# A change to a kernel

A Trainium2 kernel in raw Bass. Each change is traced through the code before it is run; then its result is given, and at the end why.

## The inputs

From the reference program:

~~~python
D_MODEL = 1024
BATCH = 1
SEQ = 2048
DEPTH = 1
D_MIX = D_MODEL
D_RET = D_MIX // 2
D_POOL = D_MIX - D_RET
RET_HEADS = 8
RET_HEAD_DIM = D_RET // RET_HEADS
RET_CHUNK = 128
ROPE_BASE = 10000.0
POOL_WINDOWS = (2, 4, 8, 16)
POOL_GROUPS = len(POOL_WINDOWS)
POOL_GROUP_DIM = D_POOL // POOL_GROUPS
D_IN_PROJ = 4 * D_RET + D_POOL
N_EXPERTS = 32
TOP_K = 4
D_EXPERT = D_MODEL
SWIGLU_LIMIT = 7.0
SWIGLU_ALPHA = 1.702
PLE_DIM = 256
NORM_EPS = 1e-5
GN_EPS = 1e-5
D_MIX_2 = D_MODEL
ATTN_WIDTH = D_MIX_2 // 2
SSM_WIDTH = D_MIX_2 - ATTN_WIDTH
QK_NOPE_DIM = 128
QK_ROPE_DIM = 64
V_HEAD_DIM = 128
N_ATTN_HEADS = ATTN_WIDTH // V_HEAD_DIM
Q_RANK = D_MODEL // 4
KV_RANK = D_MODEL // 8
ROPE_THETA = 10000.0
Q_BLOCK = 128
SSM_GROUP_CH = 16
SSM_GROUPS = SSM_WIDTH // SSM_GROUP_CH
SSM_STATE = 64
DT_MIN = 1e-3
DT_MAX = 1e-1
EPS = 1e-6
SPLITS = (Q_RANK, KV_RANK, QK_ROPE_DIM, ATTN_WIDTH, SSM_WIDTH, SSM_WIDTH)
D_IN = sum(SPLITS)
_drawn_inputs = setup_inputs
def setup_inputs(seed=0):
    out = dict(first_inputs(seed))
    for name, value in second_inputs(seed + 1).items():
        if name != "x":
            out[name + "_2"] = value
    return out
def setup_inputs(seed=0):
    import zlib
    import numpy as np
    out = dict(_drawn_inputs(seed))
    spreads = {}
    factors = {'expert_b_gate_up': 4.244,
     'expert_b_down': 3.424,
     'norm_ple_w': 37.163,
     's5_lam_re_2': 200.0,
     'b_glu_2': 8.0,
     's5_lam_im_2': 30.176,
     's5_log_dt_2': 31.552,
     's5_b_re_2': 41.736,
     's5_b_im_2': 42.016,
     's5_c_re_2': 41.368,
     's5_c_im_2': 41.968}
    for name, (base, spread) in spreads.items():
        noise = np.random.default_rng([zlib.crc32(name.encode()), seed]).standard_normal(out[name].shape)
        drawn = base * np.exp(spread * noise) if base else spread * noise
        out[name] = __import__('jax').numpy.asarray(drawn.astype(out[name].dtype))
    for name, factor in factors.items():
        out[name] = (out[name] * factor).astype(out[name].dtype)
    return out
~~~

## The kernel

This version passes the check below. Parts that the changes do not touch are left out, as marked.

~~~python
from contextlib import ExitStack
import math
import numpy as np
import concourse.bass as bass
from concourse import mybir
F32 = mybir.dt.float32
I32 = mybir.dt.int32
U32 = mybir.dt.uint32
ALU = mybir.AluOpType
ACT = mybir.ActivationFunctionType
AX = mybir.AxisListType.X
P = 128
SEQ, D = 2048, 1024
TILES = SEQ // P
# ... lines 15 to 23 left out
ROPE_HALF = 32
INV_FREQ = [float(np.float32(10000.0 ** (-j / ROPE_HALF))) for j in range(ROPE_HALF)]
# ... lines 26 to 40 left out
    def link(self, ins):
        self.n += 1
        ins.then_inc(self.sem, 1)
        self.eng.wait_ge(self.sem, self.base + self.n)
def clear_semaphores(nc, s):
    with nc.Block() as block:
        @block.sync
        def _(sp):
            for signal in s.values():
                sp.sem_clear(signal)
def rsqrt(dve, ch, y, x, t, done=None):
# ... lines 52 to 56 left out
        last = dve.scalar_tensor_tensor(y, t, 1.5, y, ALU.add, ALU.mult)
# ... lines 58 to 77 left out
def mixer_phase(nc, I, S):
    with ExitStack() as ctx:
        sb = lambda name, shape, dt=F32: ctx.enter_context(nc.sbuf_tensor(name, shape, dt))
        pb = lambda name, w: ctx.enter_context(nc.psum_tensor(name, [P, w], F32))
# ... lines 82 to 99 left out
        ident = sb("ident", [P, P])
# ... lines 101 to 104 left out
        before = sb("before", [P, P])
# ... lines 106 to 116 left out
        freq = sb("freq", [P, ROPE_HALF])
# ... lines 118 to 126 left out
        squares = sb("squares", [P, D], mybir.dt.bfloat16)
# ... lines 128 to 200 left out
        def _(sp):
# ... lines 202 to 239 left out
            sp.dma_start(S["tok_list"].rearrange("(p n c) o -> p n (c o)", p=P, c=P),
                         zero_y[:, 0:P].bitcast(I32).unsqueeze(1).to_broadcast([P, E * CAP // (P * P), P])).then_inc(s["list_zeroed"], 16)
# ... lines 242 to 269 left out
            def zero_rows(t, q):
                sp.dma_start(unused[t][:, 2 * q:2 * q + 2, :],
                             zero_y[:, :].unsqueeze(1).to_broadcast([P, 2, BANK])).then_inc(s["y_zeroed"], 16)
# ... lines 273 to 307 left out
        def _(pool):
# ... lines 309 to 330 left out
            def body(t):
                pool.wait_ge(s["pos_done"], t + 1)
                pool.sem_inc(s["slots_seen"], 1)
# ... lines 334 to 342 left out
        def _(act):
            def norm_x(t, par):
                act.wait_ge(s["x_loaded"], t * 16 + 16)
                act.activation(squares[:, :], x_sb[:, par, :], ACT.Square, accum_out=ss1[:, :]).then_inc(s["sumsq1"], 1)
# ... lines 347 to 376 left out
            def weigh(t):
                act.wait_ge(s["mask_done"], t + 1)
                act.activation(ex[:, :], top4[:, :], ACT.Exp, bias=ntop[:, :],
                               accum_out=exsum[:, :]).then_inc(s["ex_done"], 1)
            def body(t, par, has_prev, has_next):
# ... lines 382 to 408 left out
                for n, done in enumerate(("h_half", "h_done")):
                    cols = slice(n * BANK, (n + 1) * BANK)
                    act.wait_ge(s[done], t + 1)
                    act.activation(squares[:, cols], h_sb[:, cols], ACT.Square,
                                   accum_out=ss2[:, n:n + 1]).then_inc(s["sumsq2"], 1)
# ... lines 414 to 428 left out
            act.activation(cos[:, :, :], ang[:, :, :], ACT.Sin, scale=0.5).then_inc(s["sines"], 1)
# ... lines 430 to 444 left out
        def _(dve):
# ... lines 446 to 461 left out
            def windows():
# ... lines 463 to 474 left out
                dve.sem_inc(s["dve_setup"], 1)
# ... lines 476 to 606 left out
            dve.wait_ge(s["sines"], 1)
# ... lines 608 to 665 left out
        def _(pe):
# ... lines 667 to 719 left out
            def body(t, has_prev, has_next, has_two):
# ... lines 721 to 730 left out
                for j in range(2 * PAIRS):
                    src = rot[:, 2 * j:2 * j + 2, :, :].rearrange("p h two f -> p h (two f)")
# ... lines 733 to 850 left out
        mm = pe.matmul(out, short(k), w_low(k), start=False, stop=(k == last))
    return mm
def expert_phase(nc, I, S):
    with ExitStack() as ctx:
        sb = lambda name, shape, dt=F32: ctx.enter_context(nc.sbuf_tensor(name, shape, dt))
        pb = lambda name, w: ctx.enter_context(nc.psum_tensor(name, [P, w], F32))
# ... lines 857 to 862 left out
        ident = sb("ident2", [P, P])
# ... lines 864 to 919 left out
        def _(sp):
# ... lines 921 to 936 left out
        def _(pool):
            ch = Chain(pool, s["pool_chain"])
            make_identity(pool, ch, ident[:, :], s["ident_ready"])
            def gather(slot, g, n):
# ... lines 941 to 944 left out
                pool.sem_inc(s["rows_free"], 1)
                pool.wait_ge(s["ids_in"], g * 32 + 32)
                pool.sem_inc(s["ids_seen"], 1)
# ... lines 948 to 950 left out
                pool.sem_inc(s["ids_free"], 1)
# ... lines 952 to 964 left out
        def _(act):
# ... lines 966 to 1069 left out
            act.sem_inc(s["y_stored"], 16)
# ... lines 1071 to 1081 left out
            act.sem_inc(s["y_seen"], 1)
        @block.vector
        def _(dve):
            ch = Chain(dve, s["dve_chain"])
            dve.sem_inc(s["gu_taken"], 1)
            dve.sem_inc(s["y_taken"], 1)
# ... lines 1088 to 1100 left out
            def gates(e, g, c, n=P):
# ... lines 1102 to 1115 left out
                dve.sem_inc(s["gu_taken"], 1)
# ... lines 1117 to 1120 left out
            def take_y(e, g, n=P):
                assert ch.n == (3 * GU_CHUNKS if n == P else EXPERT_LINKS - 1), ch.n
                if n == P:
                    dve.sem_inc(s["dve_chain"], EXPERT_LINKS - ch.n)
# ... lines 1125 to 1131 left out
            def first(i, g):
                dve.sem_inc(s["bf_zeroed"], 1)
# ... lines 1134 to 1168 left out
            def mid(i, t, g):
                dve.wait_ge(s["x_ready"], g * 2 + 2)
                dve.memset(x_bf[:, :, HALF:P], 0.0)
                dve.memset(a_bf[:, :, HALF:P], 0.0).then_inc(s["bf_zeroed"], 1)
                plain(i, g, HALF)
            def last(e, g, n):
                dve.sem_inc(s["bf_zeroed"], 1)
# ... lines 1176 to 1211 left out
        def _(pe):
# ... lines 1213 to 1222 left out
            def product(out, hl, bf, c, ks, g, n):
# ... lines 1224 to 1229 left out
                pe.wait_ge(s["bf_zeroed"], g + 1)
# ... lines 1231 to 1266 left out
            pe.sem_inc(s["xT_ps"], 1)
            pe.wait_ge(s["ident_ready"], 1)
# ... lines 1269 to 1272 left out
Q_RANK, KV_RANK, ROPE_D, ATTN_W, SSM_W = 256, 128, 64, 512, 512
Z_COLS = Q_RANK + KV_RANK + ROPE_D + ATTN_W + 2 * SSM_W
Z_KV, Z_KR, Z_GA = Q_RANK, Q_RANK + KV_RANK, Q_RANK + KV_RANK + ROPE_D
Z_U, Z_GS = Z_GA + ATTN_W, Z_GA + ATTN_W + SSM_W
# ... lines 1277 to 1280 left out
def inv_rms(dve, ch, y, total, t, count, eps, done=None):
# ... lines 1282 to 1284 left out
def combine_phase(nc, I, S):
    with ExitStack() as ctx:
        sb = lambda name, shape, dt=F32: ctx.enter_context(nc.sbuf_tensor(name, shape, dt))
        pb = lambda name, w: ctx.enter_context(nc.psum_tensor(name, [P, w], F32))
# ... lines 1289 to 1296 left out
        ident = sb("ident3", [P, P])
# ... lines 1298 to 1308 left out
        squares = sb("squares3", [P, D], mybir.dt.bfloat16)
# ... lines 1310 to 1312 left out
        G = pb("G3", 2 * BANK)
# ... lines 1314 to 1326 left out
        def _(sp):
# ... lines 1328 to 1366 left out
        def _(pool):
            ch = Chain(pool, s["pool_chain"])
            make_identity(pool, ch, ident[:, :], s["ident_ready"])
            def gather(t, par, has_prev):
                if has_prev:
                    pool.wait_ge(s["y_used"], t)
                    pool.sem_inc(s["y_seen"], 1)
                ch.link(pool.tensor_copy(slots[par][:, :], S["pos"][:, bass.ds(t * TOPK, TOPK)]))
                pool.sem_inc(s["y_seen"], 1)
# ... lines 1376 to 1379 left out
                pool.sem_inc(s["y_seen"], 1)
# ... lines 1381 to 1388 left out
        def _(act):
            def square_h(t, par):
                act.wait_ge(s["h2_done"], t + 1)
                act.activation(squares[:, :], h[:, par, :], ACT.Square, accum_out=ss_h[:, :]).then_inc(s["sumsq_h"], 1)
# ... lines 1393 to 1406 left out
            def gate(t):
# ... lines 1408 to 1410 left out
                act.activation(tanh[:, BANK:], G[:, BANK:], ACT.Tanh, scale=rstd_h[:, :]).then_inc(s["tanh_done"], 1)
            def square_3(t, par):
                act.wait_ge(s["h3_done"], t + 1)
                act.activation(squares[:, :], h[:, par, :], ACT.Square, accum_out=ss_3[:, :]).then_inc(s["sumsq_3"], 1)
            def square_2(t, par):
                act.wait_ge(s["x2_done"], t + 1)
                act.activation(squares[:, :], h[:, par, :], ACT.Square, accum_out=ss_2[:, :]).then_inc(s["sumsq_2"], 1)
# ... lines 1418 to 1471 left out
        def _(dve):
# ... lines 1473 to 1479 left out
            def add_rows(t, par):
# ... lines 1481 to 1488 left out
                dve.sem_inc(s["y_used"], 1)
                dve.sem_inc(s["h2_done"], 1)
# ... lines 1491 to 1546 left out
        def _(pe):
            pe.wait_ge(s["ident_ready"], 1)
# ... lines 1549 to 1614 left out
A_HEADS, NOPE, VD = 4, 128, 128
QH = NOPE + ROPE_D
A_SCALE = QH ** -0.5
# ... lines 1618 to 1620 left out
GS, GC, NS = 32, 16, 64
QS = GS // 2
DQ = 2 * QS
T = 8
CHUNKS = SEQ // T
CT = CHUNKS // P
SLOTS = T + 1
# ... lines 1628 to 1634 left out
    one = float(1 << 23)
# ... lines 1636 to 1650 left out
def first_of_attention(shared):
    at, views = 0, []
    for words in (2 * A_HEADS * QH, A_HEADS * (NOPE + VD), 2, 1, TILES, TILES * RANK, TILES * ROPE_D):
        views.append(shared[:, at:at + words])
        at += words
    w_uq, w_ukv, gain_q, gain_kv, pos_i, z_c, z_kr = views
    return (w_uq.rearrange("p (k h n) -> p k h n", k=2, h=A_HEADS), w_ukv.rearrange("p (h n) -> p h n", h=A_HEADS), gain_q, gain_kv,
            pos_i.bitcast(I32), z_c.rearrange("p (t d) -> p t d", t=TILES), z_kr.rearrange("p (t d) -> p t d", t=TILES))
def states_phase(nc, I, S):
    with ExitStack() as ctx:
        sb = lambda name, shape, dt=F32: ctx.enter_context(nc.sbuf_tensor(name, shape, dt))
        sem = lambda name: ctx.enter_context(nc.semaphore(name))
        region_a = sb("region_a", [P, DQ * 2 * P])
        region_b = S["shared"]
        X, lr2, li2 = S["X"], S["lr2"], S["li2"]
        U = sb("U", [P, GS, CHUNKS])
        G = sb("G", [P, DQ, 2, SLOTS * GC])
        x_flat = X[:, :, :, :].rearrange("p c r q -> p (c r q)")
        u_rows = x_flat[:, 0:CT * T * SSM_W].rearrange("p (a s d) -> p a s d", a=CT, s=T)
        g_flat = G[:, :, :, :].rearrange("p q r m -> p (q r m)")
        tmp_a = [g_flat[:, n * 2048:(n + 1) * 2048].rearrange("p (q s h) -> p q s h", q=QS, s=T) for n in range(2)]
        part_g = QS // 4
        g_size = part_g * SLOTS * GC
        used = DQ * 2 * SLOTS * GC - 2 * g_size
        C = g_flat[:, used:used + 2 * DQ * GC].rearrange("p (r q h) -> p r q h", r=2, q=DQ)
        b_raw = g_flat[:, 4096:4096 + 2 * DQ * GC].rearrange("p (r q h) -> p r q h", r=2, q=DQ)
        b_t = [g_flat[:, 5120 + n * DQ * GC:5120 + (n + 1) * DQ * GC].rearrange("p (q h) -> p q h", q=DQ) for n in range(2)]
        pw_t = [g_flat[:, 6144 + n * 8 * DQ:6144 + (n + 1) * 8 * DQ].rearrange("p (n r q) -> p n r q", n=4, r=2) for n in range(2)]
        C_last = sb("C_last", [P, 2, part_g, GC])
        A1 = region_a[:, :].rearrange("p (q r m) -> p q r m", q=DQ, r=2)
        A1T = region_b[:, :].rearrange("p (q r m) -> p q r m", q=DQ, r=2)
# ... lines 1682 to 1688 stand in the diff
        cut = lambda at, n: per_state[:, at * DQ:(at + n) * DQ].rearrange("p (n q) -> p n q", n=n)
        par_, fac = cut(10, 3), cut(13, 2)
        lre, dt, mag, ang, turns, sin, cos, den, num, t5 = [cut(n, 1)[:, 0, :] for n in range(10)]
        pw = sb("pw", [P, SLOTS, 2, DQ])
        b_bar = sb("b_bar", [P, 2, DQ, GC])
        skip = sb("skip", [GC, GS])
        skip_m = per_state[0:GC, 0:GS * GC].rearrange("p (g m) -> p g m", g=GS)
        ident = sb("ident5", [P, P])
        PS = [ctx.enter_context(nc.psum_tensor(f"PS{n}", [P, BANK], F32)) for n in range(6)]
# ... lines 1698 to 1704 stand in the diff
        ctx.enter_context(nc.allow_non_contiguous_dma(reason="small parameter tables"))
        ctx.callback(clear_semaphores, nc, s)
        block = ctx.enter_context(nc.Block())
        def w_bank(pair, g2):
            return (4 if pair % 2 == 0 else 0) + g2
        def states_in(q):
            src = PS[q % 4][:, :].rearrange("p (r c) -> p r c", r=2)
            dst = X[:, 1:CHUNKS + 1, :, q] if q < QS else X[:, 0:CHUNKS, :, q]
            return dst.rearrange("p c r -> p r c"), src
        def out_tables(dve, ch, d, part):
            qs = slice(d * QS + part * part_g, d * QS + (part + 1) * part_g)
            shape = [P, part_g, SLOTS, GC]
            order = slice(None, None, -1 if d else 1)
            p = [pw[:, order, r, qs].rearrange("p s q -> p q s").unsqueeze(3).to_broadcast(shape) for r in range(2)]
            values = C_last[:, :, :, :] if qs.stop == DQ else C[:, :, qs, :]
            c = [values[:, r].unsqueeze(2).to_broadcast(shape) for r in range(2)]
            out = [G[:, qs, r, :].rearrange("p q (s h) -> p q s h", h=GC) for r in range(2)]
# ... lines 1722 to 1725 left out
            ch.link(dve.tensor_tensor(tmp_g[1], c[1], p[0], ALU.mult))
            ch.link(dve.scalar_tensor_tensor(out[1], tmp_g[0], -1.0, tmp_g[1], ALU.mult, ALU.subtract))
        @block.sync
        def _(sp):
# ... lines 1730 to 1742 stand in the diff
                    n = (r * 2 + d) * 4
                    for dup in range(2):
                        sp.dma_start(c_nat[:, n:n + 4, dup, :], src).then_inc(s["c_in"], 16)
# ... lines 1746 to 1753 stand in the diff
            sp.dma_start(w_ukv, I["w_ukv_2"][0].rearrange("p (h n) -> p h n", h=A_HEADS)).then_inc(S["w_kv_in"], 16)
            sp.dma_start(gain_q, I["q_norm_g_2"][0].rearrange("(k p) -> p k", p=P)).then_inc(S["gains_in"], 16)
            sp.dma_start(gain_kv, I["kv_norm_g_2"][0].rearrange("(k p) -> p k", p=P)).then_inc(S["gains_in"], 16)
# ... lines 1757 to 1762 stand in the diff
        @block.gpsimd
# ... lines 1764 to 1776 stand in the diff
            act.activation(par_[:, :, :], PS[0][:, 0:3 * DQ], ACT.Copy).then_inc(s["raw_sb"], 1)
# ... lines 1778 to 1783 stand in the diff
                src = PS[1 + n][:, :].rearrange("p (q g h) -> p q g h", g=2, h=GC)
                for g2 in range(2):
# ... lines 1786 to 1802 stand in the diff
                    act.activation(A1T[:, 2 * n:2 * n + 2, :, :], PS[4 + n % 2][:, :], ACT.Copy).then_inc(s["a_sb"], 1)
                for q in range(QS * d, QS * d + QS):
                    act.wait_ge(s["s_ps"], q + 1)
                    dst, src = states_in(q)
                    act.activation(dst, src, ACT.Copy).then_inc(s["s_act"], 1)
            for n in range(16):
                act.wait_ge(s["w_ps"], n + 1)
                d, first = n // 8, n % 8 // 2 * 8 + n % 2
                src, gs = PS[w_bank(n // 2, n % 2)][0:GC, :].rearrange("p (g m) -> p g m", g=4), slice(first, first + 7, 2)
                if d == 0:
                    act.activation(lags[:, gs, (T - 1) * GC:], src, ACT.Copy).then_inc(s["w_sb"], 1)
                else:
                    act.activation(lags[:, gs, 0:(T - 1) * GC], src[:, :, 0:(T - 1) * GC], ACT.Copy)
                    act.activation(lag0[:, gs, :], src[:, :, (T - 1) * GC:], ACT.Copy).then_inc(s["w_sb"], 1)
        @block.vector
        def _(dve):
            ch = Chain(dve, s["dve_chain"])
            tt = lambda out, a, b, op: dve.tensor_tensor(out, a, b, op)
            dve.wait_ge(s["params"], 48)
            dve.tensor_copy(raw[:, 2, :].rearrange("q (g p) -> q g p", g=2),
                            logdt[:, :].unsqueeze(2).to_broadcast([DQ, 2, NS])).then_inc(s["raw_ready"], 1)
            im = par_[:, 1, :]
            dve.wait_ge(s["raw_sb"], 1)
# ... lines 1826 to 1831 left out
            dve.sem_inc(s["ang_ready"], 1)
# ... lines 1833 to 1837 left out
            dve.wait_ge(s["sines"], 1)
# ... lines 1839 to 1852 left out
            for n in (1, 2, 4):
                shape = [P, n, 2, DQ]
                a = pw[:, 1:1 + n, :, :]
                by = [pw[:, n, r, :].unsqueeze(1).unsqueeze(1).to_broadcast(shape) for r in range(2)]
                tt(pw_t[0][:, 0:n, :, :], a, by[0], ALU.mult)
                ch.link(tt(pw_t[1][:, 0:n, :, :], a[:, :, ::-1, :], by[1], ALU.mult))
                out = pw[:, 1 + n:1 + 2 * n, :, :]
                tt(out[:, :, 0, :], pw_t[0][:, 0:n, 0, :], pw_t[1][:, 0:n, 0, :], ALU.subtract)
                ch.link(tt(out[:, :, 1, :], pw_t[0][:, 0:n, 1, :], pw_t[1][:, 0:n, 1, :], ALU.add))
            dve.sem_inc(s["powers_ready"], 1)
            for r in range(2):
                dve.tensor_copy(lr2[:, r, :], pw[:, T, 0, :])
            dve.tensor_copy(li2[:, 0, :], pw[:, T, 1, :])
            dve.tensor_scalar(li2[:, 1, :], pw[:, T, 1, :], -1.0, None, ALU.mult)
            dve.wait_ge(s["b_in"], 64)
            f = [fac[:, r, :].unsqueeze(2).to_broadcast([P, DQ, GC]) for r in range(2)]
            for r, op in ((0, ALU.subtract), (1, ALU.add)):
                tt(b_t[0][:, :, :], f[0], b_raw[:, r, :, :], ALU.mult)
                ch.link(tt(b_t[1][:, :, :], f[1], b_raw[:, 1 - r, :, :], ALU.mult))
                ch.link(tt(b_bar[:, r, :, :], b_t[0][:, :, :], b_t[1][:, :, :], op))
            dve.sem_inc(s["b_ready"], 1)
# ... lines 1874 to 1880 stand in the diff
                b = [b_bar[:, r, qs, :].unsqueeze(2).to_broadcast(shape) for r in range(2)]
                for r, op in ((0, ALU.subtract), (1, ALU.add)):
                    tt(tmp_a[0], b[r], p[0], ALU.mult)
                    ch.link(tt(tmp_a[1], b[1 - r], p[1], ALU.mult))
                    ch.link(tt(A1[:, qs, r, :].rearrange("p q (s h) -> p q s h", h=GC), tmp_a[0], tmp_a[1], op))
                dve.sem_inc(s["A1_ready"], 1)
            dve.memset(X[:, 0, :, 0:QS], 0.0)
            dve.memset(X[:, CHUNKS, :, QS:], 0.0)
            dve.wait_ge(s["C_ready"], 1)
            dve.wait_ge(s["u_sb"], 16)
            ch.link(dve.tensor_copy(C_last[:, :, :, :], C[:, :, DQ - part_g:, :]))
            for d in range(2):
# ... lines 1893 to 1898 stand in the diff
            pe.wait_ge(s["raw_ready"], 1)
# ... lines 1900 to 1920 stand in the diff
                pe.wait_ge(s["A1_ready"], d + 1)
                for n in range(8 * d, 8 * d + 8):
                    if n > 1:
                        pe.wait_ge(s["a_sb"], n - 1)
                    for m in range(4):
                        mm = pe.transpose(PS[4 + n % 2][:, m * P:(m + 1) * P], A1[:, 2 * n + m // 2, m % 2, :], ident[:, :])
                    mm.then_inc(s["a_ps"], 1)
                pe.wait_ge(s["a_sb"], 8 * d + 8)
                for q in range(QS * d, QS * d + QS):
                    if q > 3:
                        pe.wait_ge(s["s_act"], q - 3)
                    for g2 in range(2):
                        for r in range(2):
                            mm = pe.matmul(PS[q % 4][NS * g2:NS * g2 + NS, r * CHUNKS:(r + 1) * CHUNKS],
                                           A1T[:, q, r, NS * g2:NS * g2 + NS], U[:, 2 * (q % QS) + g2, :], start=True, stop=True)
                    mm.then_inc(s["s_ps"], 1)
            pe.wait_ge(s["s_act"], DQ)
            for n in range(0, 16, 2):
                d = n // 8
                pe.wait_ge(s["G_ready"], d + 1)
                if n > 3:
                    pe.wait_ge(s["w_sb"], n - 2)
# ... lines 1943 to 1950 left out
def attention_phase(nc, I, S):
    with ExitStack() as ctx:
        sb = lambda name, shape, dt=F32: ctx.enter_context(nc.sbuf_tensor(name, shape, dt))
        pb = lambda name, w: ctx.enter_context(nc.psum_tensor(name, [P, w], F32))
        sem = lambda name: ctx.enter_context(nc.semaphore(name))
        w_uq, w_ukv, gain_q, gain_kv, pos_i, z_c, z_kr = first_of_attention(S["shared"])
# ... lines 1957 to 1959 left out
        ident = sb("ident4", [P, P])
        freq = sb("freq4", [P, ROPE_HALF])
# ... lines 1962 to 1964 left out
        ss = sb("ss4", [P, 2, TILES])
# ... lines 1966 to 1977 left out
        qr_bf = sb("qr_bf", [P, 2, A_HEADS, P], BF16)
        probs = sb("probs", [P, 2, SEQ])
        z_q = probs[:, :, :].rearrange("p two (t d) -> p (two t) d", d=Q_RANK)
        probsT = S["shared"][:, FIRST_WORDS:FIRST_WORDS + 4 * BANK].rearrange("p (n c) -> p n c", n=4)
        kr2 = probsT[:, :, :].rearrange("p n (t two d) -> p (n t) two d", two=2, d=ROPE_D)
        outs = sb("outs4", [P, 4, BANK])
        kr_t = [outs[:, n, :].rearrange("p (t f) -> p t f", f=ROPE_HALF) for n in range(4)]
# ... lines 1985 to 1987 left out
        qr_t = [outs[:, 3, n * P:(n + 1) * P].rearrange("p (h f) -> p h f", f=ROPE_HALF) for n in range(4)]
# ... lines 1989 to 1994 left out
        squares = scan[:, :, :].rearrange("p a b -> p (a b)").bitcast(BF16).rearrange("p (t d) -> p t d", t=TILES)
        rest = S["shared"][:, FIRST_WORDS + 4 * BANK:FIRST_WORDS + 4 * BANK + 8 * DQ].rearrange("p (n r q) -> p n r q", n=4, r=2)
        st, run_lr, run_li = [rest[:, n] for n in range(2)], rest[:, 2], rest[:, 3]
        SC = pb("SC4", 4 * BANK)
# ... lines 1999 to 2005 stand in the diff
        s = {n: sem("a_" + n) for n in names}
        z_ins = [s[f"z_in{g}"] for g in range(QUADS)]
        ctx.enter_context(nc.allow_non_contiguous_dma(reason="gains, a word per partition"))
        ctx.callback(clear_semaphores, nc, s)
        block = ctx.enter_context(nc.Block())
        attn_t = S["attn"].rearrange("(t p) d -> t p d", p=P)
        c_rows = lambda kt: z_c[:, kt, :]
        @block.sync
        def _(sp):
            for g in range(QUADS):
                rows = S["z"][g * BANK:(g + 1) * BANK, 0:Z_KV].rearrange("(t p) d -> p t d", p=P)
                sp.dma_start(z_q[:, 4 * g:4 * g + 4, :], rows).then_inc(z_ins[g], 16)
            for k in range(T):
                sp.dma_start(S["toep"][k * GC:(k + 1) * GC],
                             S["lags"][:, :, (T - 1 - k) * GC:(2 * T - 1 - k) * GC]).then_inc(s["toep_made"], 16)
            def store(t, par):
                sp.wait_ge(s["o_done"], t + 1)
                sp.sem_inc(s["o_seen"], 1)
# ... lines 2024 to 2028 left out
            sp.wait_ge(s["toep_made"], 16 * T)
            sp.wait_ge(s["o_stored"], 16 * TILES)
        def scan_states(pool, ch):
            tt = pool.tensor_tensor
# ... lines 2033 to 2063 left out
            for n in range(1, RUNS):
# ... lines 2065 to 2069 left out
                for d in range(2):
                    last = tt(st[1][:, :, sides[d]], ends[d][0], run_li[:, :, sides[d]], ALU.mult)
                ch.link(last)
                for d in range(2):
                    last = tt(st[0][:, :, sides[d]], st[0][:, :, sides[d]], ends[d][1], ALU.add)
                ch.link(last)
                for d in range(2):
                    last = tt(ends[d][1], st[0][:, :, sides[d]], st[1][:, ::-1, sides[d]], ALU.add)
# ... lines 2078 to 2083 left out
            for i in range(RUN - 1):
                advance(into, into, RUNS - 1, None)
                for d in range(2):
                    runs = at(d, i)[:, 1:RUNS] if d == 0 else at(d, i)[:, 0:RUNS - 1]
                    last = tt(runs, runs, into[d], ALU.add)
                ch.link(last)
        @block.gpsimd
# ... lines 2091 to 2107 stand in the diff
            act.wait_ge(s["angles_ready"], 1)
            act.activation(sin[:, :, :], cos[:, :, :], ACT.Sin)
# ... lines 2110 to 2119 stand in the diff
            for g in range(QUADS):
                cols = slice(g * BANK, (g + 1) * BANK)
                for i, dst in enumerate((kr_hi[:, cols], c_hi[:, cols], zqT[:, 0, cols], zqT[:, 1, cols])):
                    act.wait_ge(s["zT_ps"], 4 * g + i + 1)
                    act.activation(dst, SC[:, i * BANK:(i + 1) * BANK], ACT.Copy).then_inc(s["zT_act"], 1)
# ... lines 2125 to 2129 left out
            def copy_qr(t, par):
# ... lines 2131 to 2133 left out
                act.activation(qr_bf[0:ROPE_D, par, :, :], qr_hl[0:ROPE_D, par, :, :], ACT.Copy).then_inc(s["qr_ready"], 1)
            def exps(u, par, h):
                act.wait_ge(s["max_done"], u + 1)
                act.activation(probs[:, h % 2, :], SC[:, :], ACT.Exp, scale=-1.0, bias=ntop[:, h % 2:h % 2 + 1],
                               accum_out=sums[:, par, h:h + 1]).then_inc(s["exp_done"], 1)
# ... lines 2139 to 2158 left out
            act.wait_ge(s["bf_zeroed"], 1)
            copy_qr(0, 0)
            exps(0, 0, 0)
            for t in range(TILES):
                body(t, t % 2, t > 0, t < TILES - 1)
            latent_out(TILES - 1)
# ... lines 2165 to 2176 stand in the diff
            shape = [P, TILES, ROPE_HALF]
            ch.link(dve.tensor_tensor(cos[:, :, :], pos_f[:, :].unsqueeze(2).to_broadcast(shape),
                                      freq[:, :].unsqueeze(1).to_broadcast(shape), ALU.mult))
            reduce_angles(dve, ch, cos[:, :, :], turns)
            dve.sem_inc(s["angles_ready"], 1)
            dve.wait_ge(s["sines"], 1)
# ... lines 2183 to 2186 left out
            dve.wait_ge(S["z_keys_in"], 32)
            x1, x2 = z_kr[:, :, 0:ROPE_HALF], z_kr[:, :, ROPE_HALF:]
# ... lines 2189 to 2192 left out
            twice = lambda ap, n: ap[:, :, :].unsqueeze(2).to_broadcast([P, n, 2, ROPE_HALF])
            dve.tensor_tensor(kr2[:, :, :, 0:ROPE_HALF], twice(kr_t[0], TILES), twice(kr_t[1], TILES), ALU.subtract)
            dve.tensor_tensor(kr2[:, :, :, ROPE_HALF:], twice(kr_t[2], TILES), twice(kr_t[3], TILES), ALU.add).then_inc(s["kr2_ready"], 1)
            dve.wait_ge(s["sumsq"], TILES)
# ... lines 2197 to 2224 left out
            def low_qr(t, par):
                dve.wait_ge(s["qr_hi_ready"], t + 1)
                lower = qr_hl[ROPE_D:P, par, :, :]
                dve.tensor_tensor(lower, Q[ROPE_D:P, :].rearrange("p (h c) -> p h c", h=A_HEADS), lower, ALU.subtract).then_inc(s["qr_ready"], 1)
# ... lines 2229 to 2231 left out
            def normed(t, par, reused):
# ... lines 2233 to 2236 left out
                dve.tensor_tensor(o_sb[:, par, :].rearrange("p (h e) -> p h e", h=A_HEADS), Q[:, :].rearrange("p (h e) -> p h e", h=A_HEADS),
                                  recip[:, :].unsqueeze(2).to_broadcast([P, A_HEADS, VD]), ALU.mult).then_inc(s["o_done"], 1)
# ... lines 2239 to 2257 left out
            maxima(0, 0)
            for t in range(TILES):
                body(t, t % 2, t > 0, t < TILES - 1, t > 2)
            normed(TILES - 1, 1, True)
# ... lines 2262 to 2268 stand in the diff
                    pe.transpose(SC[:, n * P:(n + 1) * P], w_uq[:, k, h, 0:NOPE], ident[:, :])
            for h in range(A_HEADS):
                mm = pe.transpose(SC[:, 2 * BANK + h * P:2 * BANK + (h + 1) * P], w_ukv[:, h, 0:NOPE], ident[:, :])
            mm.then_inc(s["wT_ps"], 1)
            pe.wait_ge(s["wT_sb"], 1)
# ... lines 2274 to 2276 left out
            mm.then_inc(s["abs_ps"], 1)
            pe.wait_ge(s["kr2_ready"], 1)
            for g in range(QUADS):
                for i in range(4):
# ... lines 2281 to 2286 left out
                    for j in range(4):
                        t = 4 * g + j
                        src = (kr2[:, t, :, :].rearrange("p two d -> p (two d)"), c_rows(t), z_q[:, t, 0:P], z_q[:, t, P:2 * P])[i]
# ... lines 2290 to 2376 left out
            pe.wait_ge(s["abs_sb"], 2)
# ... lines 2378 to 2384 left out
def outputs_phase(nc, I, S):
    with ExitStack() as ctx:
# ... lines 2387 to 2389 left out
        U = S["shared"][:, :].rearrange("p (g c) -> p g c", g=GS)
        G = sb("G2", [P, DQ, 2, SLOTS * GC])
        toep = sb("toep2", [P, GS, P])
        y_rows = sb("y_rows5", [P, CT, T, SSM_W])
        ident = sb("ident52", [P, P])
        yT = [sb(f"yT{n}", [P, 2, CHUNKS]) for n in range(2)]
        PS = [ctx.enter_context(nc.psum_tensor(f"PO{n}", [P, BANK], F32)) for n in range(8)]
# ... lines 2397 to 2403 left out
        def turned_back(eng, n, a):
            src = PS[4 + 2 * (n % 2) + a][:, 0:2 * P].rearrange("c (g s h) -> c g s h", g=2, s=T)
# ... lines 2406 to 2410 left out
        def _(sp):
            for k, (a, b) in enumerate(OUT_PARTS):
                for d in range(2):
                    qs = slice(d * QS + a, d * QS + b)
                    sp.dma_start(G[:, qs, :, :], S["g_aside"][:, qs, :, :]).then_inc(part_in[k], 16)
                gs = slice(2 * a, 2 * b)
                sp.dma_start(toep[:, gs, :], S["toep"][:, gs, :]).then_inc(part_in[k], 16)
                sp.dma_start(U[:, gs, :], S["u_aside"][:, gs, :]).then_inc(part_in[k], 16)
# ... lines 2419 to 2424 left out
            sp.wait_ge(s["y_stored"], 16 * 4 * CT)
        @block.gpsimd
        def _(pool):
            make_identity(pool, Chain(pool, s["pool_chain"]), ident[:, :], s["ident_ready"])
        @block.scalar
        def _(act):
            for n in range(QS):
# ... lines 2432 to 2434 left out
                act.activation(yT[n % 2][:, 0, :], PS[2 * (n % 2)][:, 0:CHUNKS], ACT.Copy).then_inc(s["yt_act"], 1)
# ... lines 2436 to 2441 left out
        def _(dve):
            for n in range(QS):
# ... lines 2444 to 2446 left out
                dve.tensor_copy(yT[n % 2][:, 1, :], PS[2 * (n % 2) + 1][:, 0:CHUNKS]).then_inc(s["yt_dve"], 1)
# ... lines 2448 to 2453 left out
        def _(pe):
# ... lines 2455 to 2464 left out
            pe.wait_ge(s["ident_ready"], 1)
# ... lines 2466 to 2488 left out
def output_phase(nc, I, S):
    with ExitStack() as ctx:
        sb = lambda name, shape, dt=F32: ctx.enter_context(nc.sbuf_tensor(name, shape, dt))
        pb = lambda name, w: ctx.enter_context(nc.psum_tensor(name, [P, w], F32))
# ... lines 2493 to 2502 left out
        ident = sb("ident6", [P, P])
# ... lines 2504 to 2519 left out
        ss = sb("ss6", [P, 2, 3])
# ... lines 2521 to 2539 left out
        def _(sp):
# ... lines 2541 to 2552 left out
            def store(t, par):
                sp.wait_ge(s["out_ready"], t + 1)
                sp.sem_inc(s["out_seen"], 1)
# ... lines 2556 to 2599 left out
        def _(pool):
            make_identity(pool, Chain(pool, s["pool_chain"]), ident[:, :], s["ident_ready"])
        @block.scalar
        def _(act):
            def square_y(t, par):
                act.wait_ge(s["y_loaded"], t * 16 + 16)
                act.activation(y_sq[:, :], y_in[:, par, :], ACT.Square).then_inc(s["y_sq_ready"], 1)
# ... lines 2607 to 2609 left out
            def ahead(t, par):
                act.wait_ge(s["a_loaded"], t * 16 + 16)
                act.activation(sq_a[:, :], a_in[:, par, :], ACT.Square,
                               accum_out=ss[:, par, 0:1]).then_inc(s["sumsq_a"], 1)
# ... lines 2614 to 2616 left out
            def square_out(t, par):
                act.wait_ge(s["o_ps"], t + 1)
                act.activation(sq_o[:, :], OUT[par][:, :], ACT.Square, accum_out=ss[:, par, 2:3]).then_inc(s["sumsq_o"], 1)
# ... lines 2620 to 2625 left out
            def body(t, par, has_prev, has_two, has_this, has_next):
# ... lines 2627 to 2647 left out
                if has_this:
                    act.wait_ge(s["ssm_ready"], t + 1)
                    act.wait_ge(s["sumsq_a"], t + 1)
                    act.activation(sq_s[:, :], ssm[:, :], ACT.Square,
                                   accum_out=ss[:, par, 1:2]).then_inc(s["sumsq"], 1)
# ... lines 2653 to 2672 left out
        def _(dve):
# ... lines 2674 to 2703 left out
            def join(t, par, has_prev, has_two):
                n = 3 if has_two else 2
                dve.wait_ge(s["sumsq"], t + 1)
# ... lines 2707 to 2774 left out
        def _(pe):
            pe.wait_ge(s["ident_ready"], 1)
# ... lines 2777 to 2815 left out
def two_blocks(nc, I, out):
    with ExitStack() as ctx:
        sb = lambda name, shape, dt: ctx.enter_context(nc.sbuf_tensor(name, shape, dt))
        dram = lambda name, shape, dt=F32: nc.dram_tensor(name, shape, dt, kind="Internal").ap()
        S = {
            "keep": ctx,
            "pos": sb("pos", [P, TILES * TOPK], I32),
            "gates": sb("gates", [P, TILES * TOPK], F32),
            "order": sb("order", [P, E], I32),
            "starts": sb("starts", [P, E + 1], I32),
# ... lines 2826 to 2847 left out
        with ExitStack() as between:
            held = lambda name, shape: between.enter_context(nc.sbuf_tensor(name, shape, F32))
            S["shared"] = held("shared", [P, DQ * 2 * P])
            S.update({n: ctx.enter_context(nc.semaphore(n)) for n in ("w_q_in", "w_kv_in", "gains_in", "positions_in", "z_keys_in")})
# ... lines 2852 to 2871 left out
~~~

## The check

Each version is built for the chip and then run in the instruction-level simulator with its race detector on. The run must end, and the outputs must be finite and agree with the reference within bounds. A version can fail by a data race, a semaphore race, a deadlock, NaN or inf, wrong values, a read of memory that it has not written, or a refusal by the build. The simulator fills memory that was never written with NaN and refuses most reads of bytes that still belong to an earlier tile.

## Change 1, to the kernel above

~~~diff
--- before.py
+++ after.py
@@ -1682,7 +1682,7 @@
         c_nat = region_b[:, 0:16 * P].rearrange("p (n two m) -> p n two m", n=16, two=2)
         lags = region_a[0:GC, 0:GS * LAGS].rearrange("p (g m) -> p g m", g=GS)
         lag0 = region_a[0:GC, GS * LAGS:].rearrange("p (g m) -> p g m", g=GS)
-        u_perm = region_a[:, T * SSM_W:2 * T * SSM_W].rearrange("p (g s h) -> p g s h", g=GS, s=T)
+        u_perm = [r[:, T * SSM_W:2 * T * SSM_W].rearrange("p (g s h) -> p g s h", g=GS, s=T) for r in (region_a, region_b)]
         raw = region_b[0:DQ, 16 * P:19 * P].rearrange("p (n m) -> p n m", n=3)
         logdt = sb("logdt", [DQ, 2])
         per_state = sb("per_state", [P, g_size])
@@ -1698,7 +1698,7 @@
         wide = ctx.enter_context(nc.psum_tensor("wide", [P, 2 * BANK], F32))
         PS += [wide[:, 0:BANK], wide[:, BANK:]]
         tmp_g = [t[:, 0:g_size].rearrange("p (q s h) -> p q s h", q=part_g, s=SLOTS) for t in (wide, per_state)]
-        names = """params b_in c_in u_in skip_in ident_ready raw_ps raw_sb ang_ready sines c_ps C_ready u_ps
+        names = """params b_in c_in u_in0 u_in1 skip_in ident_ready raw_ps raw_sb ang_ready sines c_ps C_ready u_ps
             u_sb u_by_group powers_ready b_ready G_ready A1_ready a_ps a_sb s_ps s_act w_ps w_sb lags_ready
             put_aside dve_chain pool_chain raw_ready""".split()
         s = {n: sem("s_" + n) for n in names}
@@ -1730,13 +1730,13 @@
             for n, name in enumerate(("s5_lam_re_2", "s5_lam_im_2")):
                 sp.dma_start(raw[:, n, :], I[name][0].rearrange("d (q g) p -> (d q) (g p)", g=2)).then_inc(s["params"], 16)
             sp.dma_start(logdt[:, :], I["s5_log_dt_2"][0].rearrange("d (q g) -> (d q) g", g=2)).then_inc(s["params"], 16)
+            u_t = S["z"].rearrange("(a c s) d -> a c s d", a=CT, s=T)
+            for a in range(CT):
+                sp.dma_start(u_rows[:, a, :, :], u_t[a, :, :, Z_U:Z_GS]).then_inc(s[f"u_in{a}"], 16)
             for r, name in enumerate(("s5_b_re_2", "s5_b_im_2")):
                 for d in range(2):
                     src = I[name][0, d].rearrange("(q g) p h -> q (g p) h", g=2).rearrange("q r h -> r q h")
                     sp.dma_start(b_raw[:, r, d * QS:(d + 1) * QS, :], src).then_inc(s["b_in"], 16)
-            u_t = S["z"].rearrange("(a c s) d -> a c s d", a=CT, s=T)
-            for a in range(CT):
-                sp.dma_start(u_rows[:, a, :, :], u_t[a, :, :, Z_U:Z_GS]).then_inc(s["u_in"], 16)
             for r, name in enumerate(("s5_c_re_2", "s5_c_im_2")):
                 for d in range(2):
                     src = I[name][0, d].rearrange("g h p -> (g h) p").rearrange("(b r) p -> r b p", r=P)
@@ -1746,8 +1746,6 @@
             sp.dma_start(skip[:, :], I["s5_d_2"][0].rearrange("(g h) -> h g", h=GC)).then_inc(s["skip_in"], 16)
             sp.wait_ge(s["u_sb"], 16)
             sp.dma_start(S["u_aside"], U[:, :, :]).then_inc(s["put_aside"], 16)
-            sp.wait_ge(s["G_ready"], 2)
-            sp.dma_start(S["g_aside"], G[:, :, :, :]).then_inc(s["put_aside"], 16)
             sp.wait_ge(s["s_act"], DQ)
             w_uq, w_ukv, gain_q, gain_kv, pos_i, z_c, z_kr = first_of_attention(S["shared"])
             sp.dma_start(w_uq, I["w_uq_2"][0].rearrange("(k p) (h n) -> p k h n", p=P, h=A_HEADS)).then_inc(S["w_q_in"], 16)
@@ -1757,6 +1755,8 @@
             sp.dma_start(pos_i, I["positions_2"][0].rearrange("(t p) -> p t", p=P)).then_inc(S["positions_in"], 16)
             for dst, cols in ((z_c, slice(Z_KV, Z_KR)), (z_kr, slice(Z_KR, Z_ATTN))):
                 sp.dma_start(dst, S["z"][:, cols].rearrange("(t p) d -> p t d", p=P)).then_inc(S["z_keys_in"], 16)
+            sp.wait_ge(s["G_ready"], 2)
+            sp.dma_start(S["g_aside"], G[:, :, :, :]).then_inc(s["put_aside"], 16)
             sp.wait_ge(s["lags_ready"], 1)
             sp.dma_start(S["lags"], lags).then_inc(s["put_aside"], 16)
             sp.wait_ge(s["put_aside"], 16 * 3)
@@ -1764,13 +1764,6 @@
         def _(pool):
             ch = Chain(pool, s["pool_chain"])
             make_identity(pool, ch, ident[:, :], s["ident_ready"])
-            pool.wait_ge(s["skip_in"], 16)
-            pool.wait_ge(s["w_sb"], 16)
-            ch.link(pool.tensor_tensor(skip_m, ident[0:GC, 0:GC].unsqueeze(1).to_broadcast([GC, GS, GC]),
-                                       skip[:, :].unsqueeze(2).to_broadcast([GC, GS, GC]), ALU.mult))
-            middle = lags[:, :, (T - 1) * GC:T * GC]
-            ch.link(pool.tensor_tensor(middle, middle, lag0, ALU.add))
-            pool.tensor_tensor(middle, middle, skip_m, ALU.add).then_inc(s["lags_ready"], 1)
         @block.scalar
         def _(act):
             act.wait_ge(s["raw_ps"], 1)
@@ -1778,6 +1771,17 @@
             act.wait_ge(s["ang_ready"], 1)
             act.activation(sin, ang, ACT.Sin)
             act.activation(cos, ang, ACT.Sin, scale=0.5).then_inc(s["sines"], 1)
+            def copy_u(n):
+                a, b = n // 8, n % 8
+                act.wait_ge(s["u_ps"], n + 1)
+                act.activation(U[:, 4 * b:4 * b + 4, a * P:(a + 1) * P],
+                               PS[5 + n % 3][:, :].rearrange("p (g c) -> p g c", g=4), ACT.Copy).then_inc(s["u_sb"], 1)
+            for a in range(CT):
+                act.wait_ge(s[f"u_in{a}"], 16)
+                act.activation(u_perm[a], u_rows[:, a, :, :].rearrange("p s (g h) -> p g s h", h=GC),
+                               ACT.Copy).then_inc(s["u_by_group"], 1)
+            for n in range(16):
+                copy_u(n)
             for n in range(4):
                 act.wait_ge(s["c_ps"], n + 1)
                 r, d = n // 2, n % 2
@@ -1786,17 +1790,6 @@
                     hp = slice(NS * g2, NS * g2 + NS)
                     last = act.activation(C[hp, r, d * QS:(d + 1) * QS, :], src[hp, :, g2, :], ACT.Copy)
             last.then_inc(s["C_ready"], 1)
-            for n in range(16):
-                a, b = n // 8, n % 8
-                if b == 0:
-                    act.wait_ge(s["u_in"], 16 * CT)
-                    if a > 0:
-                        act.wait_ge(s["u_ps"], n)
-                    act.activation(u_perm, u_rows[:, a, :, :].rearrange("p s (g h) -> p g s h", h=GC),
-                                   ACT.Copy).then_inc(s["u_by_group"], 1)
-                act.wait_ge(s["u_ps"], n + 1)
-                act.activation(U[:, 4 * b:4 * b + 4, a * P:(a + 1) * P],
-                               PS[5 + n % 3][:, :].rearrange("p (g c) -> p g c", g=4), ACT.Copy).then_inc(s["u_sb"], 1)
             for d in range(2):
                 for n in range(8 * d, 8 * d + 8):
                     act.wait_ge(s["a_ps"], n + 1)
@@ -1874,7 +1867,7 @@
             shape = [P, QS, T, GC]
             for d in range(2):
                 if d == 1:
-                    dve.wait_ge(s["u_ps"], 16)
+                    dve.wait_ge(s["u_ps"], 8)
                 qs = slice(d * QS, (d + 1) * QS)
                 powers = pw[:, 0:T, :, qs] if d else pw[:, T - 1::-1, :, qs]
                 p = [powers[:, :, r, :].rearrange("p s q -> p q s").unsqueeze(3).to_broadcast(shape) for r in range(2)]
@@ -1893,6 +1886,20 @@
                 for part in range(4):
                     out_tables(dve, ch, d, part)
                 dve.sem_inc(s["G_ready"], 1)
+            dve.wait_ge(s["skip_in"], 16)
+            ch.link(tt(skip_m, ident[0:GC, 0:GC].unsqueeze(1).to_broadcast([GC, GS, GC]),
+                       skip[:, :].unsqueeze(2).to_broadcast([GC, GS, GC]), ALU.mult))
+            w_uq, w_ukv, gain_q, gain_kv, _, _, _ = first_of_attention(S["shared"])
+            dve.wait_ge(S["gains_in"], 32)
+            dve.wait_ge(S["w_q_in"], 16)
+            for k in range(2):
+                dve.tensor_scalar(w_uq[:, k, :, :], w_uq[:, k, :, :], gain_q[:, k:k + 1], -A_SCALE, ALU.mult, ALU.mult)
+            dve.wait_ge(S["w_kv_in"], 16)
+            dve.tensor_scalar(w_ukv[:, :, :], w_ukv[:, :, :], gain_kv[:, :], None, ALU.mult)
+            middle = lags[:, :, (T - 1) * GC:T * GC]
+            dve.wait_ge(s["w_sb"], 16)
+            ch.link(tt(middle, middle, lag0, ALU.add))
+            tt(middle, middle, skip_m, ALU.add).then_inc(s["lags_ready"], 1)
         @block.tensor
         def _(pe):
             pe.wait_ge(s["ident_ready"], 1)
@@ -1900,21 +1907,21 @@
             for n in range(3):
                 mm = pe.transpose(PS[0][:, n * DQ:(n + 1) * DQ], raw[:, n, :], ident[0:DQ, 0:DQ])
             mm.then_inc(s["raw_ps"], 1)
+            for n in range(16):
+                a, b = n // 8, n % 8
+                if n > 2:
+                    pe.wait_ge(s["u_sb"], n - 2)
+                pe.wait_ge(s["u_by_group"], a + 1)
+                for g in range(4):
+                    src = u_perm[a][:, 4 * b + g, :, :].rearrange("p s h -> p (s h)")
+                    mm = pe.transpose(PS[5 + n % 3][:, g * P:(g + 1) * P], src, ident[:, :])
+                mm.then_inc(s["u_ps"], 1)
             pe.wait_ge(s["c_in"], 16 * 8)
             for n in range(16):
                 mm = pe.transpose(PS[1 + n // 4][:, n % 4 * P:(n % 4 + 1) * P],
                                   c_nat[:, n, :, :].rearrange("p two m -> p (two m)"), ident[:, :])
                 if n % 4 == 3:
                     mm.then_inc(s["c_ps"], 1)
-            for n in range(16):
-                a, b = n // 8, n % 8
-                if n > 2:
-                    pe.wait_ge(s["u_sb"], n - 2)
-                pe.wait_ge(s["u_by_group"], a + 1)
-                for g in range(4):
-                    src = u_perm[:, 4 * b + g, :, :].rearrange("p s h -> p (s h)")
-                    mm = pe.transpose(PS[5 + n % 3][:, g * P:(g + 1) * P], src, ident[:, :])
-                mm.then_inc(s["u_ps"], 1)
             pe.wait_ge(s["C_ready"], 1)
             pe.wait_ge(s["u_sb"], 16)
             for d in range(2):
@@ -1999,7 +2006,7 @@
         PT = [pb("PT0", BANK), pb("PT1", BANK)]
         Q = pb("Q4", BANK)
         O = pb("O4", BANK)
-        names = """toep_made z_in0 z_in1 z_in2 z_in3 ident_ready freq_ready bf_zeroed w_ready wT_ps wT_sb abs_ps abs_sb
+        names = """toep_made z_in0 z_in1 z_in2 z_in3 ident_ready freq_ready bf_zeroed wT_ps wT_sb abs_ps abs_sb
             angles_ready sines sumsq kr2_ready scaled zT_ps zT_act zT_dve
             qn_ps qn_hi_ready qn_ready qr_ps qr2_ready qrT_ps qr_hi_ready qr_ready sc_ps max_done exp_done
             pt_ps pt_act pt_dve oT_ps oT_sb o_ps o_done o_seen o_stored dve_chain pool_chain started""".split()
@@ -2091,17 +2098,20 @@
         def _(pool):
             ch = Chain(pool, s["pool_chain"])
             make_identity(pool, ch, ident[:, :], s["ident_ready"])
+            for j in range(ROPE_HALF):
+                last = pool.memset(freq[:, j:j + 1], INV_FREQ[j])
+            last.then_inc(s["freq_ready"], 1)
             pool.wait_ge(s["ident_ready"], 1)
             ch.link(pool.memset(qr_bf[ROPE_D:P, :, :, :], 0.0))
             pool.sem_inc(s["bf_zeroed"], 1)
-            for j in range(ROPE_HALF):
-                last = pool.memset(freq[:, j:j + 1], INV_FREQ[j])
-            last.then_inc(s["freq_ready"], 1)
             pool.wait_ge(s["zT_dve"], 2 * QUADS)
             pool.sem_inc(s["started"], 1)
             scan_states(pool, ch)
         @block.scalar
         def _(act):
+            act.wait_ge(S["z_keys_in"], 32)
+            for t in range(TILES):
+                act.activation(squares[:, t, Q_RANK:], z_c[:, t, :], ACT.Square, accum_out=ss[:, 1, t:t + 1])
             act.wait_ge(s["wT_ps"], 1)
             act.activation(w_uqT[:, :, :, :], SC[:, 0:2 * BANK], ACT.Copy)
             act.activation(w_ukT[:, :, :], SC[:, 2 * BANK:3 * BANK], ACT.Copy).then_inc(s["wT_sb"], 1)
@@ -2110,10 +2120,8 @@
             act.activation(cos[:, :, :], cos[:, :, :], ACT.Sin, scale=0.5).then_inc(s["sines"], 1)
             for t in range(TILES):
                 act.wait_ge(z_ins[t // 4], 16)
-                act.wait_ge(S["z_keys_in"], 32)
-                act.activation(squares[:, t, 0:Q_RANK], z_q[:, t, :], ACT.Square, accum_out=ss[:, 0, t:t + 1])
-                act.activation(squares[:, t, Q_RANK:], z_c[:, t, :], ACT.Square,
-                               accum_out=ss[:, 1, t:t + 1]).then_inc(s["sumsq"], 1)
+                act.activation(squares[:, t, 0:Q_RANK], z_q[:, t, :], ACT.Square,
+                               accum_out=ss[:, 0, t:t + 1]).then_inc(s["sumsq"], 1)
             act.wait_ge(s["abs_ps"], 1)
             for k in range(2):
                 act.activation(w_abs[:, k, :, :], PT[k][:, :], ACT.Copy).then_inc(s["abs_sb"], 1)
@@ -2165,12 +2173,6 @@
         @block.vector
         def _(dve):
             ch = Chain(dve, s["dve_chain"])
-            dve.wait_ge(S["gains_in"], 32)
-            dve.wait_ge(S["w_q_in"], 16)
-            for k in range(2):
-                dve.tensor_scalar(w_uq[:, k, :, :], w_uq[:, k, :, :], gain_q[:, k:k + 1], -A_SCALE, ALU.mult, ALU.mult)
-            dve.wait_ge(S["w_kv_in"], 16)
-            dve.tensor_scalar(w_ukv[:, :, :], w_ukv[:, :, :], gain_kv[:, :], None, ALU.mult).then_inc(s["w_ready"], 1)
             dve.wait_ge(s["freq_ready"], 1)
             dve.wait_ge(S["positions_in"], 16)
             ch.link(dve.tensor_copy(pos_f[:, :], pos_i[:, :]))
@@ -2262,7 +2264,6 @@
         @block.tensor
         def _(pe):
             pe.wait_ge(s["ident_ready"], 1)
-            pe.wait_ge(s["w_ready"], 1)
             for k in range(2):
                 for h in range(A_HEADS):
                     n = k * A_HEADS + h
~~~

### Trace

1. Hunks in order.
- H1: `u_perm` becomes two views, columns 4096:8192 of `region_a` and of `region_b` (`S["shared"]`).
- H2: `u_in` splits into `u_in0` and `u_in1`.
- H3: SP issues the `u_rows` loads before the `b_raw` loads.
- H4, H5: the `g_aside` store and its `G_ready` wait move behind the attention preloads into `shared`.
- H6: the `skip_m` and `middle` work leaves Pool.
- H7, H8: ACT does both `u_perm` copies, then 16 `U` copies from `PS[5..7]`, before the `C` copies.
- H9: the DVE wait before A1 d=1 goes from `u_ps` 16 to 8.
- H10: DVE gains `skip_m`, the `w_uq`/`w_ukv` scaling and the `middle` adds.
- H11: PE runs the u transposes before the c transposes.
- H12, H15, H16: `w_ready`, the DVE scaling and the PE wait leave the attention phase.
- H13: the `freq` memsets come before the `qr_bf` memset.
- H14: the `z_c` squares move to the top of attention ACT.

2. Layout of `region_b`, 8192 words. `c_nat` is 0:2048, `raw` is 2048:2432, and `u_perm[1]` is 4096:8192, so these do not overlap. `A1T` has 256 words per q, so d=0 covers 0:4096 and d=1 covers 4096:8192. Can the `A1T` d=1 write meet a PE read of `u_perm[1]`? ACT writes `A1T` after `a_ps`. PE raises `a_ps` only after `pe.wait_ge(s["u_sb"], 16)`, and the last `u_sb` increment follows the `u_ps` 16 wait. That closes it. ACT writes `u_perm[1]` before its first read, which waits on `u_by_group` 2.

3. `region_a`. DVE's A1 d=0 covers 0:4096. A1 d=1 covers 4096:8192, which is `u_perm[0]`. PE trips n=0..7 read `u_perm[0]` and bring `u_ps` to 8. Trips 8..15 read `region_b`. The Trainium skill, "TensorE: Matmul & The Clock Gate", states that matmuls end in program order, so `u_ps` 8 covers every read. It also covers ACT's write, through `u_by_group` 1. H9 is sufficient.

4. u pipeline.
- Trip n=0 waits for `u_by_group` 1 and writes bank `PS[5]`.
- Trip n=3 waits for `u_sb` 1 before it reuses `PS[5]`.
- Trip n=8 waits for `u_sb` 6 and `u_by_group` 2, then writes `PS[7]`, last used by n=5, whose copy is the sixth.
- Trip n=15 waits for `u_sb` 13 and writes `PS[5]`.

ACT does the `sines` work, then waits for `u_in0`, `u_in1`, then `u_ps` n+1. None of these needs `c_ps`, so there is no cycle. Each `u_in` semaphore carries one DMA and is waited for at 16.

5. c path. PE writes `PS[1..4]` after `c_in` 128, and ACT reads each bank after `c_ps`. PE's later writes to `PS[4]` and `PS[5]` wait for `C_ready` and `u_sb` 16. `C` sits in `g_flat`. With `g_size` = 4·9·16 = 576 and `used` = 9216 − 1152 = 8064, it covers 8064:9088. This is clear of `b_raw` (4096:5120), `b_t`, `pw_t` (6144:6656) and `tmp_a` (0:4096). DVE's memsets of `X` at rows 0 and CHUNKS come before `dve.wait_ge(s["u_sb"], 16)`, and `u_rows` aliases `X` words 0:8192 with 64 words per c.

6. Is the memset `X[:, 0, :, 0:QS]` ordered after ACT's reads of `u_rows`? Words 0:16 and 32:48 lie inside `u_rows[:, 0]`, which spans 0:4096. The a=0 copy reads them, and DVE's `u_ps` 8 wait follows `u_by_group` 1, so this is ordered. `X[:, CHUNKS]` starts at word 16384, outside `u_rows`. ACT's `states_in` writes into `X` follow `s_ps`, which follows `u_sb` 16. The weaker wait of H9 leaves this safe.

7. SP preloads into `shared` without `G_ready`. They wait for `s_act` 32, which follows every PE read of `A1T` in the state matmuls. Lines 1943 to 1950, the w matmuls, are left out, so their operands are not guessed. The printed `G_ready` wait never covered those matmuls, because PE runs them after `G_ready`. DVE's `out_tables` uses `G`, `wide` and `per_state`, and none of these lie in `shared`. No ordering that mattered is lost. The `g_aside` store keeps its wait.

8. `skip_m` on DVE. It aliases `per_state[0:16, 0:512]`, which is also `tmp_g[1]`. The last reader is the `scalar_tensor_tensor` in `out_tables`, and it is wrapped in `ch.link`, which waits for completion. DVE reads `ident` without waiting for `ident_ready`. The chain `raw_sb` ← `raw_ps` ← PE's `ident_ready` wait orders that read. Both SBUF inputs start at partition 0. `skip_in` is waited for at 16.

9. Scaling on DVE.
- `gains_in` 32 covers both gain DMAs.
- `w_q_in` 16 and `w_kv_in` 16 each cover one DMA.
- The three `tensor_scalar` instructions write disjoint ranges in place, so none reads another's output.
- SP issues these loads after `s_act` 32 and no longer after `G_ready`, so DVE's waits can be met.
- The last scaling carries no increment. The following `ch.link(tt(middle, ...))` and the `lags_ready` instruction come later on the same engine.
- The attention PE read lies in a later `nc.Block`, after a separate block that clears the semaphores. That read is sound if block ends drain all engines, and `lr2` and `li2` are already handed across without an increment of their own. The builder's block exit is not printed.

10. `middle`. The wait on `w_sb` 16 covers ACT's writes of `lags` and `lag0`. The first add is linked, and the second reads `skip_m`, which is also linked. `lags_ready` 1 then releases the `lags` store. PE needs `G_ready` 2, which DVE posts before the new code, so no cycle forms.

11. Semaphores held in `S`. DVE's waits on `gains_in`, `w_q_in` and `w_kv_in` now happen in the phase that increments them. `z_keys_in` and `positions_in` are still waited for in attention.

12. Attention ACT. The `z_c` squares wait for `z_keys_in` 32 and write `squares[:, t, 256:]` and `ss[:, 1, t]` with no increment. DVE reads `ss` after `sumsq` 16, raised by the last `z_q` square. The Trainium skill, "PSUM — Partial Sum Buffer", gives the ScalarE queue as strict FIFO. About twenty ACT instructions lie between the last `z_c` square and the final increment. Even before the change, the `ss[:, 0]` writers carried no increment of their own. `squares` aliases `scan`, and Pool's scan starts after `zT_dve`, later than all the squares. The other uses of `scan` are left out.

13. Pool reorder. The `freq` memsets touch only `freq`. `bf_zeroed` still follows the linked memset, and `freq_ready` stays on the last memset.

14. Weighing. No printed line shows a race, a cycle or a wrong index. The riskiest new accesses are these:
- The A1 d=1 write over `u_perm[0]`, closed by `dve.wait_ge(s["u_ps"], 8)`.
- The `A1T` write over `u_perm[1]`, closed by `pe.wait_ge(s["u_sb"], 16)`.
- The cross-phase read of the scaled weights, which rests on the block end.

The forecast is a pass.

Verdict before the run: it passes the check (chance of passing: 82 in 100).

### Result

The version failed with a data race.

~~~text
RaceCondition: Serialization hazard (Pool instruction with Q7 core 4 writing SBUF partitions 64-79 then Pool instruction with Q7 core 0 writing SBUF partitions 64-79): the earlier instruction is Pool instruction #473 and engine Pool is only synchronized with Pool instructions through #441 when the current instruction issues; two Q7 cores both reading, or both writing, the same 16 SBUF partitions at the same time can corrupt data and hang the Pool engine (seen on trn2 hardware). Make the Pool engine wait for the earlier instruction's completion before it issues the current one.
Earlier instruction:
I-17440 :  PL Memset out=[dt.float32@freq4_set+31:[[32, 128], [1, 1]]] mode=Const constant=957076594  update:S[a_freq_ready]++1
Current instruction:
I-17442 :  PL Memset wait:S[a_ident_ready]>=1 out=[dt.bfloat16@qr_bf_set+65536:[[1024, 64], [1, 1024]]] mode=Const constant=0  update:S[a_pool_chain]++1
~~~

## Trying a fix

The message sets Pool instruction #473, the `freq4` memset of column 31, against the `qr_bf` memset that follows it. Pool is synchronized only through #441, and 473 - 441 = 32 is the count of `freq` memsets. Q7 cores are counted from the operand's start partition: `freq` starts at 0, so core 4 writes 64-79; `qr_bf[ROPE_D:P]` starts at 64, so core 0 writes 64-79. The current memset waits only for `a_ident_ready`. The kernel before linked the `qr_bf` memset ahead of the `freq` loop; the reorder in `attention_phase` put the unwaited loop first, and step 13 weighed only addresses. Pool must see the last `freq` memset complete before the `qr_bf` memset. A wait on `freq_ready` there keeps the new order. No other printed place shows this slip.

~~~diff
--- before.py
+++ after.py
@@ -2103,4 +2103,5 @@
             last.then_inc(s["freq_ready"], 1)
             pool.wait_ge(s["ident_ready"], 1)
+            pool.wait_ge(s["freq_ready"], 1)
             ch.link(pool.memset(qr_bf[ROPE_D:P, :, :, :], 0.0))
             pool.sem_inc(s["bf_zeroed"], 1)
~~~

`freq_ready` reaches 1 when the last `freq` memset completes on all cores, and each core takes its instructions in order, so all 32 memsets are covered. The increment comes from an earlier Pool instruction with no new dependency, so no cycle forms, and DVE's own wait at 1 is unaffected. The remaining risk is a fault in left-out lines that this stop hid, such as other uses of `scan` or the handover of scaled weights at the block end. Chance of passing: 88 in 100.

The patched version passed the check.

The run confirms the cause and the forecast: the added wait removes the reported fault and keeps the change's order. It was run in the simulator, not on a chip. It gives up any overlap of the `freq` and `qr_bf` memsets. Whether the kept `ident_ready` wait is still needed was not run. The cause's "step 13 weighed only addresses" is too narrow: that step also followed `bf_zeroed` and `freq_ready`.

## Why change 1 failed

Two Q7 cores must not both read, or both write, the same 16 SBUF partitions at the same time: the message states this. It goes by partitions, and the two tensors that it names differ. `ch.link` protected these lines before the change. The Trainium skill, "GPSIMD Engine Reference", agrees that consecutive Pool instructions are no barrier between cores. On trn2 the overlap has been seen to corrupt data and hang the engine, by the message; whether the cores meet depends on timing.

The trace in hindsight. Step 13 went wrong. Its sentence "The `freq` memsets touch only `freq`" is true of the bytes, but the step stopped at bytes and signals. It never compared start partitions, and so assumed that neighbouring Pool instructions on different tensors need no order.

The diff shows both slices, `freq[:, j:j + 1]` and `qr_bf[ROPE_D:P, :, :, :]`, and the printed `link` shows that the old order held a completion wait between them. Step 1 listed the swap without the loss of that wait, and step 14's "No printed line shows a race" is false.

The orderings in steps 2, 3 and 6 hold on a recount. Steps 9 and 12 leaned partly on what the passing code does. The patched version leaves those lines alone and passes in the simulator, which settles nothing for the chip.

To carry over. When Pool instructions are reordered, take every two that no longer have a completion wait such as `ch.link` between them, neighbours or not, and compare them by start partition and partition range. If different Q7 cores would both read, or both write, the same 16 partitions, a wait is needed even when the tensors differ.
